# A change to a kernel

A Trainium2 kernel in raw Bass. Each change is traced through the code before it is run; then its result is given, and at the end why.

## The inputs

From the reference program:

~~~python
D_MODEL = 2048
BATCH = 1
SEQ = 512
DEPTH = 1
GRID_W = 64
CTX_LEN = 256
HEAD_DIM = 128
A_Q_HEADS = 6
A_KV_HEADS = 2
B_Q_HEADS = 6
B_KV_HEADS = 2
CONV_CH = D_MODEL - (A_Q_HEADS + B_Q_HEADS) * HEAD_DIM
CONV_WIDTH = 3
WINDOW = 128
Q_BLOCK = 128
ROPE_BASE = 10000.0
ROPE_PAIRS = HEAD_DIM // 4
NORM_EPS = 1e-6
NEG_INF = -1e30
ATTN_SCALE = HEAD_DIM ** -0.5
FFN_HIDDEN = ((8 * D_MODEL + 3 * 256 - 1) // (3 * 256)) * 256
KV_W_A = A_KV_HEADS * HEAD_DIM
KV_W_B = B_KV_HEADS * HEAD_DIM
OFF_AK = 0
OFF_AV = OFF_AK + KV_W_A
OFF_BK = OFF_AV + KV_W_A
OFF_BV = OFF_BK + KV_W_B
KV_COLS = OFF_BV + KV_W_B
OFF_AQ = KV_COLS
OFF_BQ = OFF_AQ + A_Q_HEADS * HEAD_DIM
OFF_CONV = OFF_BQ + B_Q_HEADS * HEAD_DIM
IN_COLS = OFF_CONV + 3 * CONV_CH
N_MOD = 6
kernel_name = "hybrid_parallel_groups_dit_block"
_drawn_inputs = setup_inputs
def setup_inputs(seed: int = 0) -> dict:
    key = jax.random.key(seed)
    ks = jax.random.split(key, 20)
    f32 = jnp.float32
    D, F, L = D_MODEL, FFN_HIDDEN, DEPTH
    def nrm(k, shape, scale):
        return jax.random.normal(k, shape, f32) * scale
    return {
        "x": nrm(ks[0], (BATCH, SEQ, D), 1.0),
        "c": nrm(ks[1], (BATCH, D), 1.0),
        "ctx": nrm(ks[2], (BATCH, CTX_LEN, D), 1.0),
        "c_ctx": nrm(ks[3], (D,), 1.0),
        "w_ada": nrm(ks[4], (L, D, N_MOD * D), D ** -0.5),
        "b_ada": nrm(ks[5], (L, N_MOD * D), 0.01),
        "g_mix_pre": 1.0 + nrm(ks[6], (L, D), 0.02),
        "g_mix_post": 1.0 + nrm(ks[7], (L, D), 0.02),
        "g_ffn_pre": 1.0 + nrm(ks[8], (L, D), 0.02),
        "g_ffn_post": 1.0 + nrm(ks[9], (L, D), 0.02),
        "w_in": nrm(ks[10], (L, D, IN_COLS), D ** -0.5),
        "q_norm": 1.0 + nrm(ks[11], (L, HEAD_DIM), 0.02),
        "k_norm": 1.0 + nrm(ks[12], (L, HEAD_DIM), 0.02),
        "sink": nrm(ks[13], (L, B_Q_HEADS), 1.0),
        "conv_w": nrm(ks[14], (L, CONV_WIDTH, CONV_CH), CONV_WIDTH ** -0.5),
        "w_out": nrm(ks[15], (L, D, D), D ** -0.5),
        "w_gate": nrm(ks[16], (L, D, F), D ** -0.5),
        "w_up": nrm(ks[17], (L, D, F), D ** -0.5),
        "w_down": nrm(ks[18], (L, F, D), F ** -0.5),
    }
def setup_inputs(seed=0):
    import zlib
    import numpy as np
    out = dict(_drawn_inputs(seed))
    spreads = {}
    factors = {'b_ada': 3.278,
     'g_mix_pre': 3.392,
     'g_mix_post': 4.75,
     'g_ffn_pre': 4.723,
     'g_ffn_post': 58.927,
     'q_norm': 35.022,
     'k_norm': 102.883,
     'sink': 8.0}
    for name, (base, spread) in spreads.items():
        noise = np.random.default_rng([zlib.crc32(name.encode()), seed]).standard_normal(out[name].shape)
        drawn = base * np.exp(spread * noise) if base else spread * noise
        out[name] = __import__('jax').numpy.asarray(drawn.astype(out[name].dtype))
    for name, factor in factors.items():
        out[name] = (out[name] * factor).astype(out[name].dtype)
    return out
~~~

## The kernel

This version passes the check below. Parts that the changes do not touch are left out, as marked.

~~~python
from contextlib import ExitStack
import concourse.bass as bass
from concourse import mybir
ALU = mybir.AluOpType
ACT = mybir.ActivationFunctionType
AX = mybir.AxisListType
F32 = mybir.dt.float32
F32R = mybir.dt.float32r
P = 128
D = 2048
KC = D // P
SEQ = 512
CTX = 256
TOK = SEQ + CTX
NQB = SEQ // P
HEADS = 12
# ... lines 17 to 19 left out
EPS = 1e-6
NEG = -1e30
SCALE = float(P) ** -0.5
UCOLS = 256
UCH = 4
# ... lines 25 to 31 stand in the diff
U_IN = ADA0_UNITS
# ... lines 33 to 40 stand in the diff
R_H = BASE
R_C = R_H + 65536
R_QKV = R_C + 32768
R_STAGE = R_QKV + 49152
R_WHI = R_STAGE + 16384
R_WLO = R_WHI + 16384
R_ACC = R_WLO + 16384
R_SMALL = R_ACC + 4096
def slot_in(u):
# ... lines 50 to 59 stand in the diff
def ffn_fills(slot):
    return ADA0_UNITS // 4 + (2 * (IN_JOBS + OUT_JOBS) if slot < 2 else 0)
def key_window(i):
    h, n = divmod(i, NQB)
    if h < A_HEADS:
        return 0, SEQ
    lo, hi = max(n - 1, 0), min(n + 2, NQB)
    return P * lo, P * (hi - lo)
def hybrid_block(nc, a, out):
    ctx = ExitStack()
    def sb(name, shape, at, dt=F32):
        return nc.alloc_sbuf_tensor_at(name, shape, dt, offset=at)
    def sem(name):
        return ctx.enter_context(nc.semaphore(name))
    with ctx:
        PS = ctx.enter_context(nc.psum_tensor("PS", [P, 8, 512], F32))
        psf = PS[:, :, :].rearrange("p b n -> p (b n)")
        xtok = sb("xtok", [P, 6, D], R_H)
        junk = sb("junk", [P, D], R_H + 49152)
        row4 = sb("row4", [4, 1024], R_H + 57344)
        hhi = sb("hhi", [P, KC, SEQ], R_H, F32R)
        hlo = sb("hlo", [P, KC, SEQ], R_H + 32768, F32R)
        tsq = sb("tsq", [P, 2, SEQ], R_H)
        fsum = sb("fsum", [P, SEQ], R_H + 4096)
        otok = sb("otok", [P, NQB, D], R_H + 32768)
        chi = sb("chi", [P, KC, CTX], R_C, F32R)
        clo = sb("clo", [P, KC, CTX], R_C + 16384, F32R)
# ... lines 87 to 95 stand in the diff
        xT = sb("xT", [P, KC, TOK], R_QKV)
        qT = sb("qT", [P, HEADS, SEQ], R_QKV)
        kT = sb("kT", [P, 4, TOK], R_QKV + 24576)
        vv = sb("vv", [P, 6, 512], R_QKV + 36864)
        ktmp = sb("ktmp", [P, 8, TOK], R_QKV)
        xtok2 = sb("xtok2", [P, NQB, D], R_QKV)
        grow = sb("grow", [P, D], R_QKV + 32768)
        h2t = sb("h2t", [P, 3, SEQ], R_QKV + 32768)
        diag = sb("diag", [P, KC, P], R_QKV + 40960)
        facc = sb("facc", [P, KC, SEQ], R_QKV)
        hidhi = sb("hidhi", [P, 4, SEQ], R_QKV + 32768, F32R)
        hidlo = sb("hidlo", [P, 4, SEQ], R_QKV + 40960, F32R)
        stage = sb("stage", [P, RING, UNIT], R_STAGE)
        whi = sb("whi", [P, RING, UNIT], R_WHI, F32R)
        wlo = sb("wlo", [P, RING, UNIT], R_WLO, F32R)
        rows = sb("rows", [P, 2, P], R_ACC)
        acc = sb("acc", [P, 1024], R_ACC)
        sg = sb("sg", [P, 2, SEQ], R_ACC)
        at = [R_SMALL]
        def small(name, shape, dt=F32):
# ... lines 116 to 118 left out
            t = sb(name, shape, at[0], dt)
# ... lines 120 to 122 left out
        ones = small("ones", [P, P])
        prob.append(sb("prob2", [P, TOK], at[0]))
# ... lines 125 to 133 left out
        modc = small("modc", [P, 96])
# ... lines 135 to 156 left out
        v_in = a["w_in"].rearrange("(k p) n -> p k n", p=P)
# ... lines 158 to 167 left out
        stage_in = [sem(f"stage_in{s}") for s in range(RING)]
# ... lines 169 to 175 left out
        lo_ready = sem("lo_ready")
        unit_used = sem("unit_used")
# ... lines 178 to 189 left out
        ada_sum = sem("ada_sum")
        mod_add = sem("mod_add")
        bank_act = sem("bank_act")
# ... lines 193 to 197 left out
        qswap = sem("qswap")
        qsq_made = sem("qsq_made")
        qsum = sem("qsum")
        qdone = sem("qdone")
        zdone = sem("zdone")
        conv_y = sem("conv_y")
# ... lines 204 to 213 left out
        o_hi = sem("o_hi")
        o_lo = sem("o_lo")
# ... lines 216 to 245 left out
        def _(sp):
            def w_load(slot, src):
                sp.dma_start(stage[:, slot, :].rearrange("p (k n) -> p k n", k=UCH), src).then_inc(stage_in[slot], 16)
            for b in range(4):
                for k in range(KC):
                    u = 16 * b + k
                    if u >= RING:
                        sp.wait_ge(lo_ready, u - RING + 1)
                    sp.dma_start(stage[:, u % RING, :], v_ada[:, k, 1024 * b:1024 * b + 1024])\
                        .then_inc(stage_in[u % RING], 16)
            for q in range(2):
                sp.wait_ge(lo_ready, U_IN - 3 + q)
                w_load(q, v_in[:, 4 * q:4 * q + 4, 0:UCOLS])
# ... lines 259 to 268 stand in the diff
                    src = v_out[:, k:k + UCH, bass.ds(j * UCOLS, UCOLS)]
                    sp.wait_ge(lo_ready, U_OUT - 1 + q + 4 * j)
                    w_load(q % 2, src)
            sp.wait_ge(lo_ready, U_FFN)
            sp.wait_ge(ada_used, 128)
            def ffn_loads(g):
                r = 0
                for pair in range(2):
                    for w in (v_gate, v_up):
                        for q in range(4):
                            sp.wait_ge(lo_ready, U_FFN - 3 + r + GROUP_UNITS * g)
                            w_load(r % RING, w[:, 4 * q:4 * q + 4, bass.ds(512 * g + UCOLS * pair, UCOLS)])
                            r += 1
                for d in range(8):
                    sp.wait_ge(lo_ready, U_FFN - 3 + r + GROUP_UNITS * g)
                    w_load(r % RING, v_down[:, bass.ds(4 * g, 4), UCOLS * d:UCOLS * d + UCOLS])
                    r += 1
            with sp.Fori(0, GROUPS) as g:
                ffn_loads(g)
            for t in range(NQB):
                sp.wait_ge(o_made, 2 * t + 2)
                sp.dma_start(o_tok[:, t, :], otok[:, t, :]).then_inc(stored, 16)
            sp.wait_ge(stored, 16 * NQB)
        @block.gpsimd
        def _(pool):
            nc.gpsimd.memset(ones[:], 1.0).then_inc(setup, 1)
            nc.gpsimd.memset(silp[:, :].bitcast(F32), 0.0).then_inc(setup, 1)
            pool.wait_ge(lo_ready, ADA0_UNITS)
            for k in range(KC):
# ... lines 298 to 305 left out
            pool.wait_ge(x1_done, NQB)
            nc.gpsimd.memset(facc[:, :, :].rearrange("p c n -> p (c n)"), 0.0).then_inc(facc_zero, 1)
        @block.scalar
        def _(act):
            def copy_(dst, src):
                return nc.scalar.activation(dst, src, ACT.Copy)
            def split_hi(u, slot, count):
                act.wait_ge(stage_in[slot], 16 * count)
                act.wait_ge(unit_used, u - RING + 1)
                copy_(whi[:, u % RING, :], stage[:, slot, :]).then_inc(hi_ready, 1)
            def sqrt_(use, dst, src):
                act.wait_ge(rms, RSQRT_STEPS * use + 1)
                nc.scalar.activation(dst, src, ACT.Sqrt).then_inc(rms, 1)
            ld = lambda dst, src: act.dma_start(dst, src).then_inc(const_in, 16)
# ... lines 320 to 343 left out
            def keep_row(b):
                act.wait_ge(unit_used, 16 * b + 16)
                if b:
                    act.wait_ge(row_turned, b)
                copy_(row4[:, :], psf[0:4, 1024 * (b % 2):1024 * (b % 2) + 1024]).then_inc(row_kept, 1)
# ... lines 349 to 353 left out
            for u in range(ADA0_UNITS):
                act.wait_ge(stage_in[u % RING], 16 * (u // RING + 1))
                if u >= RING:
                    act.wait_ge(unit_used, u - RING + 1)
                copy_(whi[:, u % RING, :], stage[:, u % RING, :]).then_inc(hi_ready, 1)
# ... lines 359 to 375 left out
            for j in range(KC):
                act.wait_ge(h_t, 2 * j + 1)
                copy_(hhi[:, j, :], xT[:, j, 0:SEQ]).then_inc(h_hi, 1)
                act.wait_ge(h_t, 2 * j + 2)
                copy_(chi[:, j, :], xT[:, j, SEQ:TOK]).then_inc(h_hi, 1)
            def swap(dst, src, done):
                for s in range(4):
                    act.dma_start(dst[32 * (s ^ 1):32 * (s ^ 1) + 32, :], src[32 * s:32 * s + 32, :])\
                        .then_inc(done, 16)
            def k_job(b):
                act.wait_ge(unit_used, U_IN + 8 * b + 4)
                if b:
                    act.wait_ge(kdone, 2)
                else:
                    act.wait_ge(h_lo, 2 * KC)
                copy_(ktmp[:, 0, 0:SEQ], PS[:, 0, :]).then_inc(bank_act, 1)
                copy_(ktmp[:, 0:2, SEQ:TOK], PS[:, 2, :].rearrange("p (s n) -> p s n", s=2)).then_inc(bank_act, 1)
                act.wait_ge(bank_act, 4 * b + 2)
                swap(ktmp[:, 7, 0:SEQ], ktmp[:, 0, 0:SEQ], kswap)
                if b == 0:
                    nc.scalar.activation(ktmp[:, 2, :], ktmp[:, 0, :], ACT.Square).then_inc(ksq, 1)
                    act.wait_ge(bank_dve, 1)
                    nc.scalar.activation(ktmp[:, 3, :], ktmp[:, 1, :], ACT.Square).then_inc(ksq, 1)
            def k_swap_second(b):
                act.wait_ge(bank_dve, 2 * b + 1)
                act.wait_ge(kdone, 2 * b + 1)
                swap(ktmp[:, 7, 0:SEQ], ktmp[:, 1, 0:SEQ], kswap)
            def v_job(b):
                act.wait_ge(unit_used, U_IN + 8 * b + 8)
# ... lines 405 to 431 stand in the diff
                    k_job(0)
                if e == U_IN + 6:
                    sqrt_(1, ktmp[:, 5, :], ktmp[:, 4, :])
                if e == U_IN + 7:
                    k_swap_second(0)
                if e == U_IN + 8:
                    v_job(0)
                    sqrt_(2, ktmp[:, 5, :], ktmp[:, 4, :])
                if e == U_IN + 12:
                    k_job(1)
                if e == U_IN + 14:
# ... lines 443 to 450 stand in the diff
            act.wait_ge(unit_used, U_OUT)
            for c in range(4):
                act.wait_ge(conv_y, c + 1)
                copy_(hhi[:, 12 + c, :], gpre[:, c, :]).then_inc(o_hi, 1)
            def exp_item(i):
                h = i // NQB
# ... lines 457 to 459 left out
                if i == 2:
                    act.wait_ge(qdone, HEADS)
# ... lines 462 to 466 left out
                if h >= A_HEADS:
                    nc.scalar.activation(esink[:, i:i + 1], sinkc[:, h - A_HEADS:h - A_HEADS + 1], ACT.Exp,
                                         bias=nb[:, i:i + 1]).then_inc(es_done, 1)
            def keep_pt(i):
# ... lines 471 to 476 stand in the diff
                      psf[:, 2048 + lo:2048 + lo + w].rearrange("p (k n) -> p k n", n=P)).then_inc(pt_lat, 1)
            def keep_o_hi(h):
                act.wait_ge(o_done, h + 1)
                copy_(hhi[:, h, :], PS[:, 6 + h % 2, :]).then_inc(o_hi, 1)
            for i in range(4 * HEADS + LAG):
                if i < 4 * HEADS:
                    exp_item(i)
                if i >= LAG:
                    keep_pt(i - LAG)
                if i % 4 == 3 and i > 4:
                    keep_o_hi(i // 4 - 1)
            keep_o_hi(HEADS - 1)
            for t in range(NQB):
                act.dma_start(xtok2[:, t, :], a["x"][P * t:P * t + P, :]).then_inc(x2_in, 16)
            def y_squares(j):
                for t in range(NQB):
                    act.wait_ge(bank_dve, 4 + 2 * j + t // 2 + 1)
                    if j or t:
                        act.wait_ge(y_sq, NQB * j + t)
                    nc.scalar.activation(ysq[:], ytok[:, t, UCOLS * j:UCOLS * j + UCOLS], ACT.Square,
                                         accum_out=yss[:, t, j:j + 1]).then_inc(y_sq, 1)
            def keep_gate_row(c):
                act.wait_ge(g_row, c + 1)
                copy_(grow[:, 512 * c:512 * c + 512], PS[:, 6 + c % 2, :]).then_inc(g_kept, 1)
            for u in range(U_OUT + 4, U_FFN + 4):
# ... lines 502 to 504 left out
                else:
                    act.wait_ge(stage_in[u - U_FFN], 16 * (ffn_fills(u - U_FFN) + 1))
                    act.wait_ge(unit_used, e)
                    copy_(whi[:, u % RING, :], stage[:, u - U_FFN, :]).then_inc(hi_ready, 1)
# ... lines 509 to 521 left out
            for j in range(KC):
# ... lines 523 to 528 left out
                copy_(hhi[:, j, :], h2t[:, j % 3, :]).then_inc(h2_hi, 1)
            def squares(d):
                act.wait_ge(unit_used, U_END - 8)
                for j in (2 * d, 2 * d + 1):
# ... lines 533 to 535 left out
                    nc.scalar.activation(tsq[:, j % 2, :], facc[:, j, :], ACT.Square).then_inc(f_sq, 1)
# ... lines 537 to 539 left out
            def keep_f(c):
                act.wait_ge(f_turned, c + 1)
                for t in range(2):
                    copy_(facc_tok[:, c, t, :], PS[:, 4 + t, :]).then_inc(f_kept_act, 1)
            def ffn(g, last):
                for r in range(GROUP_UNITS):
                    def silu(half):
                        act.wait_ge(unit_used, U_FFN + 1 + r + GROUP_UNITS * g)
# ... lines 548 to 550 left out
                    def upper(half):
                        for s in range(2):
                            act.wait_ge(hid_done, 4 * g + 2 * half + s + 1)
                            copy_(hidhi[:, 2 * half + s, :], sg[:, s, :]).then_inc(hid_hi, 1)
# ... lines 555 to 562 left out
                    if not (last and r >= GROUP_UNITS - RING):
                        act.wait_ge(stage_in[r % RING], 16 * (ffn_fills(r % RING) + r // RING + 2) + 96 * g)
                        act.wait_ge(unit_used, U_FFN + 1 + r + GROUP_UNITS * g)
                        copy_(whi[:, r % RING, :], stage[:, r % RING, :]).then_inc(hi_ready, 1)
# ... lines 567 to 571 left out
        def _(dve):
# ... lines 573 to 577 left out
            def split_lo(u, slot):
                dve.wait_ge(hi_ready, u + 1)
                nc.vector.tensor_tensor(wlo[:, u % RING, :], stage[:, slot, :], whi[:, u % RING, :].bitcast(F32),
                                        ALU.subtract).then_inc(lo_ready, 1)
            def rsqrt_head(use, dst, sums, n):
                nc.vector.tensor_scalar(dst, sums, 1.0 / n, EPS, ALU.mult, ALU.add).then_inc(rms, 1)
# ... lines 584 to 625 left out
            nc.vector.tensor_tensor(modc[:, 0:32], msum[:, :, 0], bA[:, 0:32], ALU.add).then_inc(mods, 1)
            nc.vector.tensor_tensor(modx[:, :], msum[:, :, 1], bA[:, 0:32], ALU.add).then_inc(mods, 1)
            dve.wait_ge(mods, 2)
            nc.vector.scalar_tensor_tensor(gain[:, 0, :], modc[:, 16:32], 1.0, g_mix_pre, ALU.add, ALU.mult)\
# ... lines 630 to 634 left out
            def h_full(j):
                nc.vector.tensor_scalar(xT[:, j, 0:SEQ], xT[:, j, 0:SEQ], gain[:, 0, j:j + 1], modc[:, j:j + 1],
# ... lines 637 to 641 left out
            split_lo(U_IN + 2, 0)
            split_lo(U_IN + 3, 1)
            for j in range(KC):
                if j + 2 < KC:
                    h_full(j + 2)
                dve.wait_ge(h_hi, 2 * j + 1)
                nc.vector.tensor_tensor(hlo[:, j, :], xT[:, j, 0:SEQ], hhi[:, j, :].bitcast(F32), ALU.subtract)\
                    .then_inc(h_lo, 1)
                dve.wait_ge(h_hi, 2 * j + 2)
                nc.vector.tensor_tensor(clo[:, j, :], xT[:, j, SEQ:TOK], chi[:, j, :].bitcast(F32), ALU.subtract)\
                    .then_inc(h_lo, 1)
            seen = [0]
            def ada_step():
                n = seen[0]
# ... lines 656 to 662 stand in the diff
                    dve.wait_ge(ada_used, n)
                if k == 0:
                    nc.vector.tensor_scalar(acc[:], w, sil[:, k:k + 1], None, ALU.mult).then_inc(ada_used, 1)
# ... lines 666 to 674 stand in the diff
                nc.vector.tensor_copy(ktmp[:, 1, 0:SEQ], PS[:, 1, :]).then_inc(bank_dve, 1)
            def k_mean(s):
                dve.wait_ge(kstat, s + 1)
                rsqrt_head(1 + s, ktmp[:, 4, :], psf[:, 3072:3072 + TOK], P)
            def k_finish(b, s):
                raw, part, res = ktmp[:, s, :], ktmp[:, 7, 0:SEQ], kT[:, 2 * b + s, :]
                dve.wait_ge(bank_dve, 2 * b + 1)
                dve.wait_ge(bank_act, 4 * b + 2)
# ... lines 683 to 693 left out
                    link(nc.vector.tensor_tensor(part, part, sinT[:], ALU.mult))
                    link(nc.vector.tensor_tensor(res[:, 0:SEQ], raw[:, 0:SEQ], cosT[:], ALU.mult))
                    link(nc.vector.tensor_copy(res[:, SEQ:TOK], raw[:, SEQ:TOK]))
                    nc.vector.tensor_tensor(res[:, 0:SEQ], res[:, 0:SEQ], part, ALU.add).then_inc(kdone, 1)
            def v_job(b):
# ... lines 699 to 708 stand in the diff
                        link(nc.vector.scalar_tensor_tensor(part, part, qgs, sinT[:], ALU.mult, ALU.mult))
                        link(nc.vector.scalar_tensor_tensor(res, raw, qg, cosT[:], ALU.mult, ALU.mult))
                    else:
                        link(nc.vector.tensor_tensor(part, part, sinT[:], ALU.mult))
# ... lines 713 to 727 stand in the diff
                link(nc.vector.tensor_scalar(y, zpad[:, c, 0:SEQ], tap(0, c), None, ALU.mult))
                link(nc.vector.scalar_tensor_tensor(y, zpad[:, c, 1:SEQ + 1], tap(1, c), y, ALU.mult, ALU.add))
                link(nc.vector.scalar_tensor_tensor(y, zpad[:, c, 2:SEQ + 2], tap(2, c), y, ALU.mult, ALU.add))
                nc.vector.tensor_tensor(y, y, gpost[:, c, :], ALU.mult).then_inc(conv_y, 1)
            for u in range(U_IN + 4, U_OUT + 4):
                e = u - 3
                if e == U_IN + 4:
                    k_job(0)
                if e == U_IN + 6:
                    k_mean(0)
                if e == U_IN + 7:
                    k_finish(0, 0)
                    k_mean(1)
                if e == U_IN + 8:
                    v_job(0)
                if e == U_IN + 9:
                    k_finish(0, 1)
                if e == U_IN + 12:
                    k_job(1)
                if e == U_IN + 14:
                    k_finish(1, 0)
                if e == U_IN + 15:
# ... lines 750 to 756 stand in the diff
                    rsqrt_head(3, qss[:, 0, :], PS[:, 7, 0:24], P)
# ... lines 758 to 783 stand in the diff
                s0 = 1024 * (i % 2)
                lo, w = key_window(i)
                dve.wait_ge(s_done, i + 1)
                if h >= A_HEADS:
                    if n > 0:
                        left = psf[:, s0 + 512 - w:s0 + 512 - w + P]
                        link(nc.vector.tensor_tensor(left, left, maskl[:], ALU.add))
                    if n < NQB - 1:
# ... lines 792 to 802 left out
            def normalise(i):
                h = i // NQB
                lo, w = key_window(i)
                dve.wait_ge(p_done, i + 1)
                if h >= A_HEADS:
                    dve.wait_ge(es_done, i - NQB * A_HEADS + 1)
# ... lines 809 to 812 left out
            def keep_pt(i):
                h, n = divmod(i, NQB)
                dve.wait_ge(pt_turned, i + 1)
                if h >= 2:
                    dve.wait_ge(o_done, h - 1)
                nc.vector.tensor_copy(pt[:, h % 2, 4:6, P * n:P * n + P],
                                      PS[:, 5, 0:CTX].rearrange("p (k n) -> p k n", n=P)).then_inc(pt_ctx, 1)
            def keep_o_lo(h):
# ... lines 821 to 833 stand in the diff
            def gate_diag():
                dve.wait_ge(mod_add, 2)
                nc.vector.tensor_tensor(gain[:, 2, :], modc[:, 32:48], g_mix_post, ALU.mult).then_inc(mods, 1)
                dve.wait_ge(mods, 5)
                for k in range(KC):
# ... lines 839 to 841 left out
            def y_job(j):
                dve.wait_ge(unit_used, U_OUT + 4 * j + 4)
                for s in range(2):
                    nc.vector.tensor_copy(ytok[:, 2 * s:2 * s + 2, UCOLS * j:UCOLS * j + UCOLS],
                                          PS[:, 2 * (j % 3) + s, :].rearrange("p (t n) -> p t n", t=2))\
                        .then_inc(bank_dve, 1)
            def y_gate(j):
                dve.wait_ge(y_sq, NQB * j + NQB)
                dve.wait_ge(g_kept, j // 2 + 1)
                y = ytok[:, :, UCOLS * j:UCOLS * j + UCOLS]
                g = grow[:, UCOLS * j:UCOLS * j + UCOLS].unsqueeze(1).broadcast_to([P, NQB, UCOLS])
                nc.vector.tensor_tensor(y, y, g, ALU.mult).then_inc(y_gated, 1)
            gate_diag()
            for u in range(U_OUT + 4, U_FFN + 4):
# ... lines 856 to 860 left out
                for _ in range(ada_steps(u)):
                    ada_step()
# ... lines 863 to 865 left out
            dve.wait_ge(mod_add, 8)
            nc.vector.scalar_tensor_tensor(gain[:, 3, :], modc[:, 64:80], 1.0, g_ffn_pre, ALU.add, ALU.mult)\
                .then_inc(mods, 1)
            nc.vector.tensor_tensor(gain[:, 4, :], modc[:, 80:96], g_ffn_post, ALU.mult).then_inc(mods, 1)
# ... lines 870 to 874 left out
            dve.wait_ge(x2_in, 16 * NQB)
# ... lines 876 to 878 left out
            dve.wait_ge(x1_sq, NQB)
# ... lines 880 to 903 left out
            def ffn(g, last):
                for r in range(GROUP_UNITS):
                    if r in (7, 15):
                        half = r // 8
                        dve.wait_ge(unit_used, U_FFN + 1 + r + GROUP_UNITS * g)
# ... lines 909 to 917 left out
                    if r >= 16:
                        d = r - 16
                        dve.wait_ge(unit_used, U_FFN + 1 + r + GROUP_UNITS * g)
# ... lines 921 to 928 left out
                    if not (last and r >= GROUP_UNITS - RING):
                        dve.wait_ge(hi_ready, U_FFN + RING + 1 + r + GROUP_UNITS * g)
                        nc.vector.tensor_tensor(wlo[:, r % RING, :], stage[:, r % RING, :],
                                                whi[:, r % RING, :].bitcast(F32), ALU.subtract).then_inc(lo_ready, 1)
# ... lines 933 to 952 left out
        def _(pe):
            mm = nc.tensor.matmul
# ... lines 955 to 966 left out
            def turn_rows(b):
                pe.wait_ge(row_kept, b + 1)
                for q in range(8):
                    n = 4 * (8 * b + q)
                    last = nc.tensor.transpose(PS[:, 6, n:n + 4], row4[:, P * q:P * q + P], ident[0:4, 0:4])
                last.then_inc(row_turned, 1)
            pe.wait_ge(silp_ready, 2)
            for u in range(ADA0_UNITS):
                b, k = divmod(u, KC)
                if k == 0 and b >= 2:
                    pe.wait_ge(row_kept, b - 1)
                pe.wait_ge(lo_ready, u + 1)
                c4 = silp[:, 4 * k:4 * k + P]
                for s in range(2):
                    mm(PS[:, 2 * (b % 2) + s, :], c4, whi[:, u % RING, 512 * s:512 * s + 512],
                       start=(k == 0), stop=False)
                    last = mm(PS[:, 2 * (b % 2) + s, :], c4, wlo[:, u % RING, 512 * s:512 * s + 512],
                              start=False, stop=(k == KC - 1))
                last.then_inc(unit_used, 1)
                if 24 <= u < 48:
# ... lines 987 to 991 left out
                    for i in range(4):
                        n = P * (4 * c + i)
                        last = nc.tensor.transpose(PS[:, 4 + g % 2, P * i:P * i + P], xtok[:, t, n:n + P], ident[:])
                    last.then_inc(x_turned, 1)
# ... lines 996 to 1006 stand in the diff
                    u = U_IN + 8 * b + q
                    pe.wait_ge(lo_ready, u + 1)
                    for i in range(UCH):
                        k = UCH * q + i
                        if first:
                            pe.wait_ge(h_lo, 2 * k + 2)
                        for s in range(2):
                            w = wt(u % RING, i, s)
                            three(PS[:, s, :], w, (hhi[:, k, :], hlo[:, k, :]), k == 0, k == KC - 1)
                            last = three(PS[:, 2, CTX * s:CTX * s + CTX], w, (chi[:, k, :], clo[:, k, :]),
                                         (k, s) == (0, 0), (k, s) == (KC - 1, 1))
                    last.then_inc(unit_used, 1)
            def k_sum(s):
# ... lines 1020 to 1022 left out
                mm(PS[:, 6, :], ones[:], ktmp[:, 2 + s, 0:SEQ], start=True, stop=True)
                mm(PS[:, 7, 0:CTX], ones[:], ktmp[:, 2 + s, SEQ:TOK], start=True, stop=True).then_inc(kstat, 1)
            def v_units(b):
                for q in range(4):
                    u = U_IN + 8 * b + 4 + q
                    pe.wait_ge(lo_ready, u + 1)
                    for i in range(UCH):
                        k = UCH * q + i
                        w = (whi[:, u % RING, UCOLS * i:UCOLS * i + UCOLS],
                             wlo[:, u % RING, UCOLS * i:UCOLS * i + UCOLS])
                        for t in range(6):
                            if t < 4:
                                x = (hhi[:, k, P * t:P * t + P], hlo[:, k, P * t:P * t + P])
                            else:
                                x = (chi[:, k, P * (t - 4):P * (t - 3)], clo[:, k, P * (t - 4):P * (t - 3)])
                            last = three(PS[:, 3 + t // 2, UCOLS * (t % 2):UCOLS * (t % 2) + UCOLS], x, w,
                                         k == 0 and t % 2 == 0, k == KC - 1 and t % 2 == 1)
# ... lines 1040 to 1050 stand in the diff
            k_units(0, True)
            v_units(0)
            banks_empty(2, 1)
            k_units(1, False)
            banks_empty(4, 2)
            v_units(1)
            banks_empty(8, 4)
            def product(banks, slot, q, first, last_, x=(hhi, hlo), chunk_ready=None):
                for i in range(UCH):
# ... lines 1060 to 1062 left out
                    for s in range(2):
                        last = three(PS[:, banks + s, :], wt(slot, i, s), (x[0][:, k, :], x[1][:, k, :]),
                                     first and i == 0, last_ and i == UCH - 1)
                return last
            def q_sum(j):
                pe.wait_ge(qsq_made, 2 * j + 2)
                for s in range(2):
                    for n in range(NQB):
                        c = NQB * (2 * j + s) + n
                        last = mm(PS[:, 7, c:c + 1], qsq[:, s, P * n:P * n + P], ones[:, 0:1], start=True, stop=True)
                last.then_inc(qsum, 1)
            def q_units(i3, sums):
                for r in range(3):
# ... lines 1076 to 1093 stand in the diff
                kv = h // GROUP
                lo, w = key_window(i)
                if n == 0:
                    pe.wait_ge(qdone, h + 1)
                if i >= 2:
# ... lines 1099 to 1101 left out
                mm(psf[:, s0 + 512 - w:s0 + 512], qb, kT[:, kv, lo:lo + w], start=True, stop=True)
                mm(psf[:, s0 + 512:s0 + TOK], qb, kT[:, kv, SEQ:TOK], start=True, stop=True).then_inc(s_done, 1)
            def turn(i):
                lo, w = key_window(i)
                pe.wait_ge(pn_done, i + 1)
# ... lines 1107 to 1112 stand in the diff
                for k in range(2):
                    last = nc.tensor.transpose(PS[:, 5, P * k:P * k + P], prob[i % 3][:, 512 + P * k:640 + P * k], ident[:])
                last.then_inc(pt_turned, 1)
            def values(h):
                kv = h // GROUP
# ... lines 1118 to 1124 stand in the diff
                mm(o, vv[:, 4, P * kv:P * kv + P], pt[:, h % 2, 4, :], start=True, stop=False)
                mm(o, vv[:, 5, P * kv:P * kv + P], pt[:, h % 2, 5, :], start=False, stop=False)
                for k in range(4):
                    q0, q1 = (0, SEQ) if h < A_HEADS else (P * max(k - 1, 0), P * min(k + 2, NQB))
                    last = mm(o[:, q0:q1], vv[:, k, P * kv:P * kv + P], pt[:, h % 2, k, q0:q1], start=False,
                              stop=(k == 3))
                last.then_inc(o_done, 1)
            def out_unit(banks, q):
                k0 = UCH * OUT_ORDER[q]
                for i in range(UCH):
                    k = k0 + i
                    w = (whi[:, q, UCOLS * i:UCOLS * i + UCOLS], wlo[:, q, UCOLS * i:UCOLS * i + UCOLS])
                    for t in range(NQB):
                        o = (hhi[:, k, P * t:P * t + P], hlo[:, k, P * t:P * t + P])
                        last = three(PS[:, banks + t // 2, UCOLS * (t % 2):UCOLS * (t % 2) + UCOLS], o, w,
                                     (q, i, t % 2) == (0, 0, 0), (q, i, t % 2) == (3, UCH - 1, 1))
                last.then_inc(unit_used, 1)
            def first_out_unit(q, chunks):
                pe.wait_ge(lo_ready, U_OUT + 1 + q)
                pe.wait_ge(o_lo, chunks)
                out_unit(0, q)
            def gate_row(c):
# ... lines 1147 to 1149 left out
                for i in range(4):
                    last = mm(PS[:, 6 + c % 2, P * i:P * i + P], ones[:], diag[:, 4 * c + i, :], start=True, stop=True)
                last.then_inc(g_row, 1)
            for i in range(4 * HEADS + LAG):
# ... lines 1154 to 1157 left out
                if i == 4 * HEADS + 1:
                    pe.wait_ge(p_done, 4 * HEADS)
# ... lines 1160 to 1171 left out
            pe.wait_ge(pt_lat, 4 * HEADS)
            pe.wait_ge(pt_ctx, 4 * HEADS)
            with pe.Fori(0, 2) as i3:
                for r in range(3):
                    if r == 2:
                        pe.wait_ge(bank_dve, 4 + 2 + 6 * i3)
                    for q in range(4):
                        pe.wait_ge(lo_ready, U_OUT + 5 + 4 * r + q + 12 * i3)
# ... lines 1180 to 1182 left out
            for q in range(4):
                pe.wait_ge(lo_ready, U_FFN - 3 + q)
                out_unit(2, q)
            def turn_x1(j):
                if j >= 2:
                    pe.wait_ge(h2_t, j - 1)
                for t in range(NQB):
                    last = mm(PS[:, 4 + j % 2, P * t:P * t + P], ytok[:, t, P * j:P * j + P], diag[:, t, :],
                              start=True, stop=True)
                last.then_inc(h2_turned, 1)
# ... lines 1193 to 1196 left out
            pe.wait_ge(x1_diag, NQB)
            turn_x1(0)
            turn_x1(1)
            def turn_f(c):
# ... lines 1201 to 1204 left out
                for t in range(NQB):
                    for i in range(4):
                        last = nc.tensor.transpose(PS[:, 4 + t, P * i:P * i + P],
                                                   facc[:, 4 * c + i, P * t:P * t + P], ident[:])
                last.then_inc(f_turned, 1)
            def ffn(g, first=False, last=False):
                r = 0
                for job in range(4):
                    if job < 2:
                        if not first:
                            pe.wait_ge(facc_done, 16 * g - 2 + 2 * job)
# ... lines 1216 to 1219 left out
                    for q in range(4):
                        pe.wait_ge(lo_ready, U_FFN + 1 + r + GROUP_UNITS * g)
                        product(2 * (job % 2), r % RING, q, q == 0, q == 3, (hhi, hlo),
                                h2_chunk if first and job == 0 else None).then_inc(unit_used, 1)
                        r += 1
                for d in range(8):
# ... lines 1226 to 1229 left out
                    pe.wait_ge(lo_ready, U_FFN + 1 + r + GROUP_UNITS * g)
                    product(2 * (d % 2), r % RING, 0, True, True, (hidhi, hidlo),
                            (lambda i: pe.wait_ge(hid_lo, 1 + i + 4 * g)) if d == 0 else None).then_inc(unit_used, 1)
# ... lines 1233 to 1241 left out
            pe.wait_ge(f_sqsum, KC)
            for t in range(NQB):
                last = mm(PS[:, 0, t:t + 1], fsum[:, P * t:P * t + P], ones[:, 0:1], start=True, stop=True)
            last.then_inc(f_stat, 1)
# ... lines 1246 to 1283 left out
~~~

## The check

Each version is built for the chip and then run in the instruction-level simulator with its race detector on. The run must end, and the outputs must be finite and agree with the reference within bounds. A version can fail by a data race, a semaphore race, a deadlock, NaN or inf, wrong values, a read of memory that it has not written, or a refusal by the build. The simulator fills memory that was never written with NaN and refuses most reads of bytes that still belong to an earlier tile.

## Change 1, to the kernel above

~~~diff
--- before.py
+++ after.py
@@ -25,7 +25,10 @@
 UNIT = UCH * UCOLS
 RING = 4
 ADA0_UNITS = 64
-IN_JOBS = 16
+KV_JOBS = 4
+CONV_JOBS = 6
+Q_JOBS = 6
+IN_JOBS = KV_JOBS + CONV_JOBS + Q_JOBS
 OUT_JOBS = 8
 GROUPS = FFN // (4 * P)
 GROUP_UNITS = 24
@@ -33,8 +36,10 @@
 U_OUT = U_IN + 4 * IN_JOBS
 U_FFN = U_OUT + 4 * OUT_JOBS
 U_END = U_FFN + GROUPS * GROUP_UNITS
-U_Q = U_IN + 16
+U_C = U_IN + 4 * KV_JOBS
+U_Q = U_C + 4 * CONV_JOBS
 RSQRT_STEPS = 7
+ADA_ITEM = 4
 LAG = 2
 OUT_ORDER = (0, 3, 1, 2)
 BASE = 16512
@@ -50,10 +55,10 @@
     v = u - U_IN
     return v % 2, ADA0_UNITS // 4 + v // 2 + 1
 def ada_steps(u):
-    if u < U_Q:
-        return (3, 3, 2)[(u - U_IN - RING) % 3]
+    if u < U_C:
+        return (1, 1, 2)[(u - U_IN - RING) % 3]
     if u < U_OUT:
-        return (2, 1, 1, 1, 2, 1, 1, 1, 2, 1, 1, 2)[(u - U_Q) % 12]
+        return (2, 1, 1, 1, 2, 1, 1, 1, 2, 1, 1, 2)[(u - U_C) % 12]
     if U_OUT + 5 <= u < U_OUT + 29:
         return (2, 1, 1)[(u - U_OUT - 5) % 3]
     return 0
@@ -87,9 +92,9 @@
         qraw = sb("qraw", [P, 2, SEQ], R_C)
         qsq = sb("qsq", [P, 2, SEQ], R_C + 4096)
         qsw = sb("qsw", [P, 2, SEQ], R_C + 8192)
-        gpre = sb("gpre", [P, 4, SEQ], R_C)
-        gpost = sb("gpost", [P, 4, SEQ], R_C + 8192)
-        zpad = sb("zpad", [P, 4, SEQ + 2], R_C + 16384)
+        gpre = sb("gpre", [P, 4, SEQ], R_C + 12288)
+        gpost = sb("gpost", [P, 4, SEQ], R_C)
+        zpad = sb("zpad", [P, 4, SEQ + 2], R_C + 20480)
         pt = sb("pt", [P, 2, 6, SEQ], R_C)
         prob = [sb(f"prob{n}", [P, TOK], R_C + 24576 + 3072 * n) for n in range(2)]
         ytok = sb("ytok", [P, NQB, D], R_C)
@@ -259,10 +264,12 @@
             for q in (2, 3):
                 sp.wait_ge(lo_ready, U_IN + q - 1)
                 w_load(q % 2, v_in[:, 4 * q:4 * q + 4, 0:UCOLS])
-            with sp.Fori(1, IN_JOBS) as j:
-                for q in range(4):
-                    sp.wait_ge(lo_ready, U_IN - 1 + q + 4 * j)
-                    w_load(q % 2, v_in[:, 4 * q:4 * q + 4, bass.ds(j * UCOLS, UCOLS)])
+            for start, end, job in ((1, KV_JOBS, 1), (KV_JOBS + Q_JOBS, IN_JOBS, KV_JOBS),
+                                    (KV_JOBS, KV_JOBS + Q_JOBS, KV_JOBS + CONV_JOBS)):
+                with sp.Fori(start, end) as j:
+                    for q in range(4):
+                        sp.wait_ge(lo_ready, U_IN - 1 + q + 4 * (job - start) + 4 * j)
+                        w_load(q % 2, v_in[:, 4 * q:4 * q + 4, bass.ds(j * UCOLS, UCOLS)])
             with sp.Fori(0, OUT_JOBS) as j:
                 for q in range(4):
                     k = UCH * OUT_ORDER[q]
@@ -405,27 +412,31 @@
                 for t in (0, 4):
                     copy_(vv[:, t:t + 2, UCOLS * b:UCOLS * b + UCOLS],
                           PS[:, 3 + t // 2, :].rearrange("p (t n) -> p t n", t=2)).then_inc(bank_act, 1)
+            def conv_job(j):
+                act.wait_ge(unit_used, U_C + 4 * j + 4)
+                if j == 4:
+                    act.wait_ge(zdone, 2)
+                for s in range(2):
+                    c = 2 * (j % 2) + s
+                    dst = (gpre[:, c, :], gpost[:, c, :], zpad[:, c, 1:SEQ + 1])[j // 2]
+                    copy_(dst, PS[:, 2 * (j % 3) + s, :]).then_inc(bank_act, 1)
             def q_job(j):
                 act.wait_ge(unit_used, U_Q + 4 * j + 4)
                 if j == 0:
                     act.wait_ge(kdone, 4)
-                if 0 < j <= 6:
+                    act.wait_ge(conv_y, 4)
+                else:
                     act.wait_ge(qdone, 2 * j)
-                if j <= 5:
+                for s in range(2):
+                    copy_(qraw[:, s, :], PS[:, 2 * (j % 3) + s, :]).then_inc(bank_act, 1)
+                act.wait_ge(bank_act, 20 + 2 * j + 2)
+                for s in range(2):
+                    swap(qsw[:, s, :], qraw[:, s, :], qswap)
+                if j < 3:
+                    if j:
+                        act.wait_ge(qsum, j)
                     for s in range(2):
-                        copy_(qraw[:, s, :], PS[:, 2 * (j % 3) + s, :]).then_inc(bank_act, 1)
-                    act.wait_ge(bank_act, 8 + 2 * j + 2)
-                    for s in range(2):
-                        swap(qsw[:, s, :], qraw[:, s, :], qswap)
-                    if j < 3:
-                        if j:
-                            act.wait_ge(qsum, j)
-                        for s in range(2):
-                            nc.scalar.activation(qsq[:, s, :], qraw[:, s, :], ACT.Square).then_inc(qsq_made, 1)
-                else:
-                    dst = gpre if j < 8 else gpost
-                    for s in range(2):
-                        copy_(dst[:, 2 * (j % 2) + s, :], PS[:, 2 * (j % 3) + s, :]).then_inc(bank_act, 1)
+                        nc.scalar.activation(qsq[:, s, :], qraw[:, s, :], ACT.Square).then_inc(qsq_made, 1)
             for u in range(U_IN + 4, U_OUT + 4):
                 e = u - 3
                 if e == U_IN + 4:
@@ -443,8 +454,12 @@
                     k_swap_second(1)
                 if e == U_IN + 16:
                     v_job(1)
-                if e > U_Q and (e - U_Q) % 4 == 0 and (e - U_Q) // 4 - 1 < 10:
-                    q_job((e - U_Q) // 4 - 1)
+                if e > U_C and (e - U_C) % 4 == 0:
+                    j = (e - U_C) // 4 - 1
+                    if j < CONV_JOBS:
+                        conv_job(j)
+                    else:
+                        q_job(j - CONV_JOBS)
                 if e == U_Q + 16:
                     sqrt_(3, qss[:, 1, :], qss[:, 0, :])
                 split_hi(u, *slot_in(u))
@@ -471,6 +486,8 @@
                 h, n = divmod(i, NQB)
                 lo, w = key_window(i)
                 act.wait_ge(pt_turned, i + 1)
+                if i == NQB:
+                    act.wait_ge(o_lo, 4)
                 if h >= 2:
                     act.wait_ge(o_done, h - 1)
                 copy_(pt[:, h % 2, lo // P:(lo + w) // P, P * n:P * n + P],
@@ -656,7 +673,7 @@
                 b, k = divmod(n, KC)
                 seen[0] += 1
                 w = stage[:, 2 + n % 2, :]
-                if k == 0 and b not in (0, 6):
+                if k == 0 and b not in (0, 5, 6):
                     mod_block(b - 1)
                 dve.wait_ge(ada_in[n % 2], 16 * (n // 2 + 1))
                 if n:
@@ -666,9 +683,9 @@
                 else:
                     nc.vector.scalar_tensor_tensor(acc[:], w, sil[:, k:k + 1], acc[:], ALU.mult, ALU.add)\
                         .then_inc(ada_used, 1)
-            def mod_block(b):
+            def mod_block(b, sums=PS[:, 6, 0:8]):
                 dve.wait_ge(ada_sum, b + 1)
-                nc.vector.tensor_tensor(modc[:, 32 + 8 * b:40 + 8 * b], PS[:, 6, 0:8],
+                nc.vector.tensor_tensor(modc[:, 32 + 8 * b:40 + 8 * b], sums,
                                         bA[:, 32 + 8 * b:40 + 8 * b], ALU.add).then_inc(mod_add, 1)
             def k_job(b):
                 dve.wait_ge(unit_used, U_IN + 8 * b + 4)
@@ -699,10 +716,10 @@
                 dve.wait_ge(unit_used, U_IN + 8 * b + 8)
                 nc.vector.tensor_copy(vv[:, 2:4, UCOLS * b:UCOLS * b + UCOLS],
                                       PS[:, 4, :].rearrange("p (t n) -> p t n", t=2)).then_inc(bank_dve, 1)
-            def q_finish(j):
-                for s in range(2):
+            def q_finish(j, heads=(0, 1)):
+                for s in heads:
                     h = 2 * j + s
-                    dve.wait_ge(bank_act, 8 + 2 * j + 2)
+                    dve.wait_ge(bank_act, 20 + 2 * j + 2)
                     dve.wait_ge(qswap, 128 * j + 128)
                     part, res, raw = qsw[:, s, :], qT[:, h, :], qraw[:, s, :]
                     if h < A_HEADS:
@@ -713,15 +730,11 @@
                         link(nc.vector.tensor_tensor(res, raw, cosT[:], ALU.mult))
                     nc.vector.tensor_tensor(res, res, part, ALU.add).then_inc(qdone, 1)
             def z_job(j):
-                dve.wait_ge(unit_used, U_Q + 4 * j + 4)
-                if j == 10:
-                    dve.wait_ge(bank_act, 8 + 20)
-                    for s in (0, SEQ + 1):
-                        nc.vector.memset(zpad[:, :, s:s + 1], 0.0).then_inc(zdone, 1)
                 for s in range(2):
-                    c = 2 * (j - 10) + s
-                    nc.vector.tensor_tensor(zpad[:, c, 1:SEQ + 1], PS[:, 2 * (j % 3) + s, :], gpre[:, c, :],
-                                            ALU.mult).then_inc(zdone, 1)
+                    c = 2 * (j - 4) + s
+                    dve.wait_ge(bank_act, 8 + 2 * j + s + 1)
+                    z = zpad[:, c, 1:SEQ + 1]
+                    nc.vector.tensor_tensor(z, z, gpre[:, c, :], ALU.mult).then_inc(zdone, 1)
             def conv(c):
                 dve.wait_ge(zdone, 3 + c)
                 y = gpre[:, c, :]
@@ -750,7 +763,11 @@
                     k_finish(1, 1)
                 if e == U_IN + 16:
                     v_job(1)
-                if (e - U_Q) % 4 == 1 and 0 <= (e - U_Q) // 4 - 1 < 6:
+                if e == U_C:
+                    dve.wait_ge(unit_used, U_C)
+                    for s in (0, SEQ + 1):
+                        nc.vector.memset(zpad[:, :, s:s + 1], 0.0).then_inc(zdone, 1)
+                if e > U_Q + 1 and (e - U_Q) % 4 == 1:
                     q_finish((e - U_Q) // 4 - 1)
                 if e == U_Q + 15:
                     dve.wait_ge(qsum, 3)
@@ -758,26 +775,23 @@
                 if e == U_Q + 18:
                     rsqrt_tail(3, qss[:, 0, :], qss[:, 1, :], qss[:, 2, :])
                     link(nc.vector.tensor_scalar(qss[:, 3, :], qss[:, 1, :], SCALE, None, ALU.mult))
-                if e == U_Q + 44:
-                    z_job(10)
-                if e == U_Q + 46:
+                if e == U_C + 20:
+                    z_job(4)
+                if e == U_C + 21:
                     conv(0)
-                if e == U_Q + 47:
+                if e == U_C + 22:
                     conv(1)
-                if e == U_Q + 48:
-                    z_job(11)
+                if e == U_C + 24:
+                    z_job(5)
+                if e == U_C + 25:
+                    conv(2)
+                if e == U_C + 26:
+                    conv(3)
                 for _ in range(ada_steps(u)):
                     ada_step()
                 if u == U_OUT + 2:
-                    mod_block(5)
+                    mod_block(4)
                 split_lo(u, slot_in(u)[0])
-            conv(2)
-            conv(3)
-            for c in range(4):
-                dve.wait_ge(o_hi, c + 1)
-                dve.wait_ge(conv_y, c + 1)
-                nc.vector.tensor_tensor(hlo[:, 12 + c, :], gpre[:, c, :], hhi[:, 12 + c, :].bitcast(F32),
-                                        ALU.subtract).then_inc(o_lo, 1)
             dve.wait_ge(mask_in, 32)
             def row_max(i):
                 h, n = divmod(i, NQB)
@@ -821,13 +835,28 @@
                 dve.wait_ge(o_hi, 4 + h + 1)
                 nc.vector.tensor_tensor(hlo[:, h, :], PS[:, 6 + h % 2, :], hhi[:, h, :].bitcast(F32), ALU.subtract)\
                     .then_inc(o_lo, 1)
+            def keep_conv_lo(c):
+                dve.wait_ge(o_hi, c + 1)
+                dve.wait_ge(conv_y, c + 1)
+                nc.vector.tensor_tensor(hlo[:, 12 + c, :], gpre[:, c, :], hhi[:, 12 + c, :].bitcast(F32),
+                                        ALU.subtract).then_inc(o_lo, 1)
             for i in range(4 * HEADS + LAG):
                 if i < 4 * HEADS:
                     row_max(i)
                 if 1 <= i <= 4 * HEADS:
                     normalise(i - 1)
+                if i < 2:
+                    q_finish(Q_JOBS - 1, (i,))
+                if i == 2:
+                    dve.wait_ge(qdone, HEADS)
                 if i >= LAG:
                     keep_pt(i - LAG)
+                if 2 <= i < 6:
+                    keep_conv_lo(i - 2)
+                if ADA_ITEM <= i < ADA_ITEM + KC:
+                    ada_step()
+                if i == ADA_ITEM + KC + 2:
+                    mod_block(5, PS[:, 5, CTX:CTX + 8])
                 if i % 4 == 0 and i > 4:
                     keep_o_lo(i // 4 - 2)
             keep_o_lo(HEADS - 1)
@@ -996,11 +1025,11 @@
                 if u in (21, 37, 53):
                     turn_rows((u - 21) // 16)
             turn_rows(3)
-            def ada_reduce(b):
+            def ada_reduce(b, bank=6, col=0):
                 pe.wait_ge(ada_used, 16 * b + 16)
                 pe.wait_ge(mod_add, b)
                 for q in range(8):
-                    last = mm(PS[:, 6, q:q + 1], acc[:, P * q:P * q + P], ones[:, 0:1], start=True, stop=True)
+                    last = mm(PS[:, bank, col + q:col + q + 1], acc[:, P * q:P * q + P], ones[:, 0:1], start=True, stop=True)
                 last.then_inc(ada_sum, 1)
             def k_units(b, first):
                 for q in range(4):
@@ -1040,11 +1069,9 @@
                     last.then_inc(unit_used, 1)
                     if b == 0 and q in (1, 2):
                         k_sum(q - 1)
-                    if (b, q) == (0, 3):
+                    if (b, q) == (1, 1):
                         pe.wait_ge(rms, 2 * RSQRT_STEPS + 1)
                         ada_reduce(0)
-                    if (b, q) == (1, 1):
-                        ada_reduce(1)
             def banks_empty(n_act, n_dve):
                 pe.wait_ge(bank_act, n_act)
                 pe.wait_ge(bank_dve, n_dve)
@@ -1076,18 +1103,17 @@
                     pe.wait_ge(bank_act, 4 + 2 * r + 6 * i3)
                     for q in range(4):
                         n = 4 * r + q
-                        pe.wait_ge(lo_ready, U_Q + 1 + n + 12 * i3)
+                        pe.wait_ge(lo_ready, U_C + 1 + n + 12 * i3)
                         product(2 * r, n % RING, q, q == 0, q == 3).then_inc(unit_used, 1)
                         if n == 9:
-                            ada_reduce(2 + i3)
+                            ada_reduce(1 + i3)
                         if n in sums:
                             q_sum(sums[n])
-            q_units(0, {6: 0, 10: 1})
-            q_units(1, {2: 2})
-            with pe.Fori(2, 4) as i3:
+            with pe.Fori(0, 2) as i3:
                 q_units(i3, {})
-            pe.wait_ge(bank_act, 28)
-            pe.wait_ge(zdone, 6)
+            q_units(2, {6: 0, 10: 1})
+            q_units(3, {2: 2})
+            pe.wait_ge(bank_act, 8 + 2 * (CONV_JOBS + Q_JOBS - 1))
             pe.wait_ge(rms, 3 * RSQRT_STEPS + 1)
             def scores(i):
                 h, n = divmod(i, NQB)
@@ -1107,6 +1133,10 @@
                 if i:
                     pe.wait_ge(pt_lat, i)
                     pe.wait_ge(pt_ctx, i)
+                else:
+                    pe.wait_ge(bank_act, 8 + 2 * (CONV_JOBS + Q_JOBS))
+                if i == ADA_ITEM + KC:
+                    ada_reduce(5, 5, CTX)
                 for k in range(w // P):
                     s = 512 - w + P * k
                     nc.tensor.transpose(psf[:, 2048 + lo + P * k:2048 + lo + P * k + P], prob[i % 3][:, s:s + P], ident[:])
@@ -1118,7 +1148,7 @@
                 pe.wait_ge(pt_lat, 4 * h + 4)
                 pe.wait_ge(pt_ctx, 4 * h + 4)
                 if h == 0:
-                    pe.wait_ge(mod_add, 6)
+                    pe.wait_ge(mod_add, 5)
                 if h >= 2:
                     pe.wait_ge(o_lo, 4 + h - 1)
                 o = PS[:, 6 + h % 2, :]
~~~

### Trace

1. Hunks in order.
- Constants: U_IN=64, U_C=80, U_Q=104, U_OUT=128, ADA_ITEM=4.
- `ada_steps`: new counts.
- `gpre` R_C+12288, `gpost` R_C, `zpad` R_C+20480.
- SP: `w_in` order kv, conv (columns 10–15), q (4–9); `lo_ready`.
- ACT: `conv_job`, `q_job`; `bank_act`, `zdone`, `conv_y`; `keep_pt` waits on `o_lo`.
- DVE: `ada_step`, `mod_block`, `q_finish`, `z_job`, memset, schedule, attention loop; bank 5.
- PE: `ada_reduce` positions, `q_units` order, `turn`, `values`.

2. SP waits. Second loop: start=10, job=4, j=10, q=0 waits 63+4·(−6)+40=79, which is u−1 for u=80. Third loop: j=4 waits 63+24+16=103 for u=104; j=9, q=3 waits 126 for u=127. The rule u−1 holds throughout.

3. Ada steps. u=68..79 gives 4·(1+1+2)=16. u=80..127 gives four periods of 16, so 80 steps by u=127. Attention items 4..19 add 16, making 96, all block 5. u=133..156 adds 32, reaching the 128 of `sp.wait_ge(ada_used, 128)`. `mod_block` runs at b=1..4 (blocks 0–3), block 4 at u=130, block 5 in attention, block 6 at b=7; the last call lies in omitted lines.

4. Do reduce and block waits close a cycle? `mod_block(0)` runs at u=80, before `split_lo(80)`, with `lo_ready`=80. `ada_reduce(0)` follows v unit 64+8+4+1=77, needs `ada_used`≥16 (u=79) and `rms`≥15 (`k_mean(1)` at u=74 and its sqrt at u=75 come earlier). `ada_reduce(1+i3)` follows unit 89+12·i3 and needs block 1+i3, finished at u=91+12·i3; `mod_block` at u=92+12·i3 finds unit 89 already split. For i3=3: unit 125, steps end at u=127, `mod_block(4)` at 130. DVE at u=127 waits only on units ≤124. No cycle. `acc` is rewritten only after `mod_block`, and block 5 starts after `mod_block(4)`.

5. `bank_act` counts. kv gives 8, conv job j ends at 10+2j (20 after j=5), q job j at 22+2j, final 32. PE's `4 + 2*r + 6*i3` for job J=3·i3+r is 4+2J=10+2(J−3): job J−3's copies. All copies are now on ACT, so banks 0–5 are freed by that wait. The bank index `2*(j%3)` fits since 6%3=0. `z_job` waits 8+2j+s+1: j=4, s=0 gives 17, the first `zpad` copy; `gpre` copies are counts 9–12 of the same engine.

6. Do conv writes hit `chi`/`clo` (R_C..+32768)? `conv_job(0)` waits `unit_used`≥84, the memset `unit_used`≥80; the last reader is unit 79. Closed. The memset columns 0 and 513 are disjoint from `1:SEQ+1`. `zdone`: 2 memsets, then 3,4, then 5,6; `conv(c)` waits 3+c, as before. `zpad` spans 4·514·4=8224 bytes, 20480..28704; `gpre` 12288..20480; `gpost` 0..8192. No overlap among them.

7. `qraw`/`qsq` (0..8192) overlay `gpost`. `q_job(0)` waits `conv_y`≥4, raised by the last reader of `gpost`. `conv(3)` runs at e=106 (u=109), needing only `zdone`. `q_job(0)` runs at e=108, u=111; DVE's u=109 needs `split_lo(108)`, whose `hi_ready` ACT gave earlier. `z_job(5)` at u=107 needs 20, from ACT's u=107. Clear. `qsw` (8192..12288) touches no conv buffer.

8. `q_finish`: condition e>105 and (e−104)%4==1 gives e=109..125, j=0..4; e ends at 128. j=5 moves into items 0 and 1. ACT's `q_job(5)` at e=128 waits `qdone`≥10, from e=125. `q_sum(0)` after n=6 of i3=2 (unit 110) needs `q_job(0)`, needing unit 107; `q_sum(2)` after unit 118; `qsum`≥3 is awaited at e=119.

9. `qT` overlays `ktmp`; `q_job(0)` keeps `kdone`≥4. `prob[0]` at 24576..27648 and `prob[1]` at 27648..30720 overlay `zpad`, last read by `conv(3)` before `conv_y`=4, which ACT has waited on. Closed through `q_job(0)`.

10. Does the first score collide with job 11's banks? PE waits `bank_act`≥8+22=30, q job 4. Job 11 (r=2) sits in banks 4–5. `scores` with s0=0 or 1024 writes psf up to 1792, banks 0–3, last used by jobs 9 and 10, both within 30. `turn(0)` writes banks 4–5 and waits 32. Covered.

11. `pt` is 2·6·2048=24576 bytes; half 0 is 0..12288 (`qraw`, `qsw`), half 1 is 12288..24576 (`gpre`, part of `zpad`). First write of half 0 is `keep_pt(0)` at i=2. DVE has `dve.wait_ge(qdone, HEADS)` at i=2; ACT has `act.wait_ge(qdone, HEADS)` in `exp_item(2)`, before its `keep_pt(0)`. The swap DMAs reading `qraw` are complete through `qswap`≥768 in `q_finish`. `qsq` is covered by `qsum` and the `rms` chain.

12. Half 1 against `gpre`. Latent chunks `pt[:,1,0:4]` occupy 12288..20480, exactly `gpre`. ACT's `keep_pt(4)` waits `o_lo`≥4, raised by `keep_conv_lo(0..3)` at items 2..5; `keep_o_lo` starts at item 8, so the first four increments are these. Each waited `o_hi`, so ACT's own reads are done too. ACT reaches `keep_pt(4)` at item 6; DVE's item 5 needs `p_done`≥5 and `keep_pt(3)`'s `pt_turned`≥4, which needs `pt_lat`≥3 from ACT item 4. No cycle. DVE's `pt[:,1,4:6]` at 20480..24576 overlays `zpad`, whose readers ended at `conv_y`=4; its first write is item 6, after `dve.wait_ge(conv_y, 4)` in item 5.

13. `hlo[:,12+c]` is written after `o_hi`, which follows `unit_used`≥128. `first_out_unit` waits `o_lo` counts whose order (conv four first) is kept.

14. `ada_reduce(5, 5, CTX)` in `turn(20)` writes bank 5 columns 256..263. Bank 5's DVE reader `keep_pt(19)` is done by `pt_ctx`≥20. ACT's `keep_pt` reads psf 2048..2560, bank 4 only. `ada_used`≥96 comes at DVE item 19; `mod_add`≥5 is long met. `start=True` clears bits of bank 5, where only transposes land and nothing accumulates.

15. Does `mod_block(5)` collide with a later transpose into bank 5? It runs at item 22, after `keep_pt(20)`, which increments `pt_ctx` to 21. `turn(21)` waits `pt_ctx`≥21, `pt_lat`≥21 and `pn_done`≥22. `normalise(21)` ran earlier in the same item 22 (`normalise(i - 1)`), before `keep_pt(20)`. So after `keep_pt(20)` completes, PE may write `PS[:,5,0:256]` while DVE reads `PS[:,5,256:264]`; no wait orders them, and `mod_add`≥6 is awaited by PE only at `ada_reduce(6)`. The columns are disjoint, but the Trainium skill's "PSUM — Partial Sum Buffer" states that two engines on one bank × quadrant collide even at disjoint columns. All 128 partitions are involved on both sides. PE's attention loop lines 1154–1157 are omitted; a `scores` wait before `turn(21)` concerns `p_done`, raised by ACT, and `qdone`, neither depending on `mod_block(5)`. This is an unordered bank conflict.

16. `values(0)` waits `mod_add`≥5, freeing bank 6 after `mod_block(4)`. Operands are legal: one PSUM input on DVE. The pool's ada loads are omitted; DVE's step order over `stage` slots 2–3 is unchanged.

17. Weighing. Counts, buffer overlays and wait chains close in steps 2–14, with no deadlock or wrong value found. The one open access is step 15: DVE's read of bank 5 in `mod_block(5, PS[:, 5, CTX:CTX + 8])` against the bank 5 transposes of `turn(21)`, unordered on every schedule by the printed semaphores. The bytes are disjoint, so detection depends on bank-level checking. The forecast is a PSUM bank conflict.

Verdict before the run: it fails with a data race (chance of passing: 36 in 100).

### Result

The version failed with a data race.

~~~text
PsumBankConflict: PSUM bank conflict (core 0): PE WRITE(PS) and the earlier DVE READ(PS) both use PSUM bank 5, partitions 0-31, and nothing orders them: the earlier instruction is DVE instruction #538 and engine PE is only synchronized with DVE instructions through #537.
Prior Instruction I-3646 : DVE TensorTensor wait:S[ada_sum]>=6 out=[dt.float32@modc_99_set+72:[[96, 128], [1, 8]]] in=[dt.float32@PS_set+2816:[[4096, 128], [1, 8]], dt.float32@colA_94_set+72:[[128, 128], [1, 8]]] op=AluOpType.add  update:S[mod_add]++1
Current Instruction I-7625 :  PE Matmult out=[dt.float32@PS_set+2560:[[4096, 128], [1, 128]]] in=[dt.float32@ident_87_set:[[128, 128], [1, 128]], dt.float32@prob0_66_set+512:[[768, 128], [1, 128]]] start_tensor_calc=True stop_tensor_calc=True is_transpose=True tile_size=(128, 128) tile_position=(0, 0) 
~~~

## Trying a fix

Step 15 found it: the DVE read is `mod_block(5, PS[:, 5, CTX:CTX + 8])`, #538; PE's write is the `prob0` context transpose of `turn(21)`, synchronized only through #537, `keep_pt(20)`. The repair must order `turn(21)` after `mod_add` reaches 6; moving the read before `keep_pt(20)` would meet `turn(20)`'s transposes.

~~~diff
--- before.py
+++ after.py
@@ -1138,4 +1138,6 @@
                 if i == ADA_ITEM + KC:
                     ada_reduce(5, 5, CTX)
+                if i == ADA_ITEM + KC + 1:
+                    pe.wait_ge(mod_add, 6)
                 for k in range(w // P):
                     s = 512 - w + P * k
~~~

`mod_block(5)` raises `mod_add` from 5 to 6, so `turn(21)` now follows its read, and later turns inherit the order. No cycle arises: DVE item 22 needs `pt_turned` 21 and `ada_sum` 6, both from `turn(20)`. `mod_add` cannot pass 6 before `ada_reduce(6)`, so no new semaphore race is expected. The remaining risk is a fault in later code that this stop hid, partly in left-out lines. Chance of passing: 88 in 100.

The patched version passed the check.

The run confirms that `pe.wait_ge(mod_add, 6)` closes the conflict and the check found no second fault behind it; the patched version was not run on a chip. DVE item 22 also needs `s_done` ≥ 23 and `p_done` ≥ 22, but `turn(21)` already depended on these through `pn_done` ≥ 22, so they add no cycle. This cures the fault and keeps the whole change. It gives up the overlap of the read with `turn(21)`, its bank 4 transposes included, which need no such order. The repair did not have to go through `mod_add`, as was said before the run. If DVE first waits for `pt_turned` ≥ 21 and then reads the sums before the copy of `keep_pt(20)`, the read comes after the transposes of `turn(20)`, and the `pt_ctx` ≥ 21 wait of `turn(21)` covers it. That version was not run.

## Why change 1 failed

The Trainium skill, "PSUM — Partial Sum Buffer", gives the rule: two engines on one bank × quadrant collide even at disjoint columns. By that page a chip raises `PSUM_COLLISION` and the reader can get wrong data when the two accesses overlap in time (not run).

Before the change the sums of block 5 went to bank 6, and `values(0)` waited for `mod_add` ≥ 6 before writing there.

The trace in hindsight. Step 15 decided it and holds. The result settles two doubts: the detector does check by bank × quadrant at disjoint columns (step 17), and the omitted PE loop lines hold no wait that covers the read (step 15). Steps 3, 9, 10 and 16 also rested on left-out lines: the last `mod_block` call, the body of `exp_item`, the waits and s0 in `scores`, and the pool's ada loads. The trace named no second fault, and the patched version passed without showing one.

To carry over. When a small result is parked in spare columns of a PSUM bank that a loop keeps rewriting, check that the next TensorE write to that bank, in the quadrants of the read, is ordered after the new read: for instance by a wait on the read's own increment, or on one from a later compute instruction of the reading engine. An increment from the preceding instruction on the reading engine does not cover it, and disjoint columns do not help.
